# A change to a kernel

A Trainium2 kernel in Tile. Each change is traced through the code before it is run; then its result is given, and at the end why.

## The inputs

From the reference program:

~~~python
D_MODEL = 1024
BATCH = 1
SEQ = 1024
DEPTH = 1
RET_HEADS = 4
RET_DK = 256
RET_DV = 512
RET_CHUNK = 128
RET_QK_W = RET_HEADS * RET_DK
RET_V_W = RET_HEADS * RET_DV
ATT_GROUPS = ((128, 1), (512, 4), (2048, 16))
N_ATT_GROUPS = len(ATT_GROUPS)
ATT_HEADS_PER_GROUP = 4
ATT_HEAD_DIM = 128
ATT_GROUP_W = ATT_HEADS_PER_GROUP * ATT_HEAD_DIM
N_ATT_HEADS = N_ATT_GROUPS * ATT_HEADS_PER_GROUP
REL_BUCKETS = 32
REL_MAX_DIST = 2048
D_FF = 4 * D_MODEL
N_BRANCHES = 2
RMS_EPS = 1e-6
GN_EPS = 1e-5
ROPE_BASE = 10000.0
IN_SIZES = ([RET_QK_W, RET_QK_W, RET_V_W, RET_V_W]
            + [ATT_GROUP_W] * (3 * N_ATT_GROUPS)
            + [D_MODEL] * N_BRANCHES)
IN_COLS = sum(IN_SIZES)
IN_OFFSETS = [sum(IN_SIZES[:i + 1]) for i in range(len(IN_SIZES) - 1)]
kernel_name = "hybrid_retention_dilated_attn_block"
_drawn_inputs = setup_inputs
def setup_inputs(seed: int = 0) -> dict:
    key = jax.random.key(seed)
    ks = jax.random.split(key, 18)
    nrm = jax.random.normal
    f32 = jnp.float32
    return {
        "x": nrm(ks[0], (BATCH, SEQ, D_MODEL), f32),
        "c": nrm(ks[1], (BATCH, D_MODEL), f32),
        "w_ada": nrm(ks[2], (DEPTH, D_MODEL, 6 * D_MODEL), f32) * D_MODEL ** -0.5,
        "b_ada": nrm(ks[3], (DEPTH, 6 * D_MODEL), f32) * 0.02,
        "norm1_g": 1.0 + 0.02 * nrm(ks[4], (DEPTH, D_MODEL), f32),
        "w_in": nrm(ks[5], (DEPTH, D_MODEL, IN_COLS), f32) * D_MODEL ** -0.5,
        "rel_bias": nrm(ks[6], (REL_BUCKETS, N_ATT_HEADS), f32) * 0.5,
        "ret_gn_g": 1.0 + 0.02 * nrm(ks[7], (DEPTH, RET_V_W), f32),
        "ret_gn_b": 0.02 * nrm(ks[8], (DEPTH, RET_V_W), f32),
        "w_ret_out": nrm(ks[9], (DEPTH, RET_V_W, D_MODEL), f32) * RET_V_W ** -0.5,
        "w_att_out": nrm(ks[10], (DEPTH, ATT_GROUP_W, D_MODEL), f32) * ATT_GROUP_W ** -0.5,
        "w_o": nrm(ks[11], (DEPTH, D_MODEL, D_MODEL), f32) * D_MODEL ** -0.5,
        "norm2_g": 1.0 + 0.02 * nrm(ks[12], (DEPTH, D_MODEL), f32),
        "w_ff1": nrm(ks[13], (DEPTH, D_MODEL, D_FF), f32) * D_MODEL ** -0.5,
        "w_ff2": nrm(ks[14], (DEPTH, D_FF, D_MODEL), f32) * D_FF ** -0.5,
        "norm_f_g": 1.0 + 0.02 * nrm(ks[15], (D_MODEL,), f32),
    }
def setup_inputs(seed=0):
    import zlib
    import numpy as np
    out = dict(_drawn_inputs(seed))
    spreads = {}
    factors = {'norm1_g': 5.291,
     'ret_gn_g': 21.418,
     'ret_gn_b': 21.525,
     'norm2_g': 13.749,
     'norm_f_g': 21.063,
     'rel_bias': 14.762}
    for name, (base, spread) in spreads.items():
        noise = np.random.default_rng([zlib.crc32(name.encode()), seed]).standard_normal(out[name].shape)
        drawn = base * np.exp(spread * noise) if base else spread * noise
        out[name] = __import__('jax').numpy.asarray(drawn.astype(out[name].dtype))
    for name, factor in factors.items():
        out[name] = (out[name] * factor).astype(out[name].dtype)
    return out
~~~

## The kernel

This version passes the check below. Parts that the changes do not touch are left out, as marked.

~~~python
import itertools
import math
from contextlib import ExitStack
import numpy as np
import concourse.bass as bass
import concourse.tile as tile
from concourse import mybir
from concourse._compat import with_exitstack
F32 = mybir.dt.float32
F32R = mybir.dt.float32r
AF = mybir.ActivationFunctionType
ALU = mybir.AluOpType
AX = mybir.AxisListType
P = 128
D = 1024
S = 1024
NK = D // P
H = 4
C = 128
NC = S // C
DV = 512
# ... lines 22 to 28 left out
GATES = tuple(i for i in range(16) if not any(i in c for c in COVER))
# ... lines 30 to 34 left out
CS_ONE = 140
CS_MH = 141
CS_W = 149
# ... lines 38 to 43 left out
VC_W = 104
class Steps:
# ... lines 46 to 50 left out
        self.marks.append(sum(len(loads) for loads, _, _ in self.steps))
    def add(self, body, loads=(), manual=False):
        self.steps.append((list(loads), body, manual))
    def run(self, pre):
# ... lines 55 to 62 left out
                raw = self.pool.tile([P, 1024], F32, tag="raw", name=f"raw{i}")
# ... lines 64 to 99 left out
        for s, (loads, body, manual) in enumerate(self.steps):
            prepare(s, len(loads))
            mine = weights_of(s)
            args = [r for r in results[s] if r is not None]
# ... lines 104 to 111 left out
def block_kernel(ctx, tc, io, stop=None, dbg=None):
    nc = tc.nc
    ctx.enter_context(tc.manual_schedule())
    def fv(t):
        return t.bitcast(F32)
    dram = ctx.enter_context(tc.tile_pool(name="dram", bufs=1, space=bass.MemoryType.DRAM))
    cst = ctx.enter_context(tc.tile_pool(name="cst", bufs=1))
    wraw = ctx.enter_context(tc.tile_pool(name="wraw", bufs=3))
    whl = ctx.enter_context(tc.tile_pool(name="whl", bufs=3))
# ... lines 121 to 132 left out
    def ps_s(name, shape=(P, 512)):
        return PS["p"].tile(list(shape), F32, tag="s", bufs=PS["n"], name=name)
    vec = cst.tile([P, VC_W], F32, name="vec")
    ct = cst.tile([P, CS_W], F32, name="ct")
    mods = cst.tile([P, 48], F32, name="mods")
# ... lines 138 to 145 left out
    ones = ct[:, CS_ONE:CS_ONE + 1]
    mhalf = ct[:, CS_MH:CS_MH + 8]
    SH1, SC1, G1, SH2, SC2, G2 = (8 * i for i in range(6))
    steps = Steps(nc, wraw, 3)
    def split_w(raw):
        hi = whl.tile([P, 1024], F32R, tag="wh", name=raw.name + "h")
        lo = whl.tile([P, 1024], F32R, tag="wl", name=raw.name + "l")
# ... lines 153 to 156 left out
    def mm3(outs, w, xs, first, last, skip=False):
        wh, wl = w
        for o, (xh, xl) in zip(outs, xs):
            nc.tensor.matmul(o, wl, xh, start=first, stop=False, skip_group_check=skip)
        for o, (xh, xl) in zip(outs, xs):
            nc.tensor.matmul(o, wh, xl, start=False, stop=False, skip_group_check=skip)
        for o, (xh, xl) in zip(outs, xs):
            nc.tensor.matmul(o, wh, xh, start=False, stop=last, skip_group_check=skip)
    def wk(w, k):
        return w[0][:, k * P:(k + 1) * P], w[1][:, k * P:(k + 1) * P]
    ORDER = ("11", "s1", "s3", "s2", "12", "22", "s4")
    OPERAND = {"11": "11", "12": "21", "s1": "t1", "s2": "t2", "s3": "t3", "22": "t4", "s4": "22"}
    BANK = {"11": 0, "12": 0, "s1": 1, "s4": 1, "s2": 2, "s3": 3, "22": 3}
    class Blocks:
# ... lines 171 to 175 left out
        def prep(self, *items):
            for q, n in items:
                b11, b12 = self.raw[q, 1][:, :512], self.raw[q, 1][:, 512:]
                b21, b22 = self.raw[q, 2][:, :512], self.raw[q, 2][:, 512:]
                if self.low and self.low[:2] == (q, {"s2": "s1", "s4": "s2"}.get(n)):
                    self.flush()
                if n[0] == "s":
                    if n == "s1":
                        self.s[q] = self.sums(f"{self.name}s{q}")
                    src = self.s[q][:, int(n == "s3")]
                    x, y = {"s1": (b21, b22), "s2": (src, b11), "s3": (b21, b11), "s4": (src, b12)}[n]
                    nc.vector.tensor_add(src, x, y)
                else:
                    src = {"11": b11, "12": b12, "22": b22}[n]
                kind = self.slots.pop(0)
                t = self.place(kind, f"{self.name}w{q}{n}")
                nc.scalar.copy(t[:, :512], src)
                self.flush()
                self.low = q, n, t, src
                self.w[q, n] = t, kind
        def flush(self):
            if self.low:
                _, _, t, src = self.low
                self.low = None
                nc.vector.tensor_sub(t[:, 512:], src, fv(t[:, :512]))
        def mm(self, q, n, ms=range(4)):
            if self.low and self.low[:2] == (q, n):
                self.flush()
            bank = BANK[n]
# ... lines 205 to 213 left out
        def post(self, q, n):
# ... lines 215 to 232 left out
        def run(self, items, sums, before=lambda q, n: None, after=lambda q, n: None, ahead=lambda q, n: False,
                rate=lambda q: 9, between=lambda q, n: None):
# ... lines 235 to 250 left out
    r0 = ExitStack()
    right0 = r0.enter_context(tc.tile_pool(name="right0", bufs=1, side="right"))
# ... lines 253 to 260 left out
    decay = right0.tile([P, H * C], F32, name="decay")
    cs = right0.tile([P, 2, S], F32, name="cossin")
    x_ctx = ExitStack()
    xpool = x_ctx.enter_context(tc.tile_pool(name="xpool", bufs=1, reuse_waits="tile"))
    def x4(name, dt=F32):
        return xpool.tile([P, 1024], dt, tag="x", bufs=26, name=name)
    xt, rb1 = [], []
# ... lines 268 to 272 left out
    def ada_load(i):
        early[i] = x4(f"em{i}")
        nc.sync.dma_start(early[i], io["w_ada"][i])
    def rstd_rows(acc, name, pool, meanwhile=None, more=()):
# ... lines 277 to 279 left out
        for i, t in enumerate(accs):
            for b in range(nb):
                nc.tensor.matmul(ss[:, b:b + 1], t[:, b * P:(b + 1) * P], ones, start=i == 0 and (b == 0 or not more),
                                 stop=i + 1 == len(accs), skip_group_check=bool(more))
        if meanwhile:
            meanwhile()
        return rstd_of(ss[:, :nb], name, pool)
    def rstd_of(ss, name, pool):
        nb = ss.shape[1]
        rs = pool.tile([P, 8], F32, tag="rs", bufs=2, name=name + "rs")
        nc.vector.tensor_scalar(rs[:, :nb], ss, 1.0 / D, RMS_EPS, op0=ALU.mult, op1=ALU.add)
        nc.gpsimd.tensor_tensor(rs[:, :nb], rs[:, :nb], mhalf[:, :nb], op=ALU.pow)
        return rs
    def rstd_bcast(rs, b0, nb, name):
        rb = ps_s(name + "rb")
        for b in range(nb):
            nc.tensor.matmul(rb[:, b * P:(b + 1) * P], rs[:, b0 + b:b0 + b + 1].to_broadcast([P, P]),
                             ident, start=True, stop=True)
        return rb[:, :nb * P]
    bs1 = xpool.tile([P, NK], F32, name="bs1")
# ... lines 300 to 308 stand in the diff
        limits = iter(limits)
        first["release"] = lambda: issue(next(limits))
    def late_low(f=None):
        if first["lows"]:
            first["lows"].pop()()
        if f:
            first["lows"].append(f)
    def plain_split(k, ts):
        nc.scalar.mul(hh[k][:, ts], xt[k][:, ts], a1[:, k:k + 1])
    def plain_low(k):
        nc.vector.scalar_tensor_tensor(hl[k], xt[k], a1[:, k:k + 1], fv(hh[k]), op0=ALU.mult, op1=ALU.subtract)
    def scale_mod(k):
        mod1(k, (SC1,))
        nc.vector.scalar_tensor_tensor(a1[:, k:k + 1], mods[:, SC1 + k:SC1 + k + 1], bs1[:, k:k + 1],
                                       vec[:, VC_N1 + k:VC_N1 + k + 1], op0=ALU.add, op1=ALU.mult)
    def shift_mod(k):
        mod1(k, (SH1,))
        sh = mods[:, SH1 + k:SH1 + k + 1]
        nc.vector.tensor_add(sh, sh, vec[:, VC_BADA + SH1 + k:VC_BADA + SH1 + k + 1])
    def h_scale(k, j):
        t = xt[k][:, 512 * j:512 * j + 512]
        nc.vector.scalar_tensor_tensor(t, t, a1[:, k:k + 1], rb1[0][:, 512 * j:512 * j + 512],
                                       op0=ALU.mult, op1=ALU.mult)
    def h_split(k, j):
        ts, sh = slice(512 * j, 512 * j + 512), mods[:, SH1 + k:SH1 + k + 1]
        t, hi, lo = xt[k][:, ts], hh[k][:, ts], hl[k][:, ts]
        nc.scalar.activation(hi, t, AF.Identity, bias=sh)
        late_low(lambda: nc.vector.scalar_tensor_tensor(lo, t, sh, fv(hi), op0=ALU.add, op1=ALU.subtract))
    def bias_rows(g):
        ps = ps_s(f"pb{g}")[:12, :384]
# ... lines 339 to 341 left out
    def bias_out(g):
        nc.sync.dma_start(brow_d[g], bias_cut(rows, g)[:12])
        for a in range(4):
            src = brow_d[g][4 * g + a:4 * g + a + 1]
            nc.sync.dma_start(bias_d[g][a], src.to_broadcast([P, 384]))
# ... lines 347 to 351 left out
    def mod_prep(i):
        def prep(raw):
            nc.vector.scalar_tensor_tensor(raw, raw, 1.0, cb, op0=ALU.mult, op1=ALU.mult,
                                           accum_out=mods[:, i:i + 1])
            nc.vector.tensor_add(mods[:, i:i + 1], mods[:, i:i + 1], vec[:, VC_BADA + i:VC_BADA + i + 1])
# ... lines 357 to 359 left out
    def proj_mm(ps, w, ks=range(NK)):
# ... lines 361 to 384 left out
    R = {}
    def open_ret():
        x_ctx.close()
        R["p"] = ret_ctx.enter_context(tc.tile_pool(name="ret", bufs=1, reuse_waits="tile"))
    def etile(name, dt=F32):
        return R["p"].tile([P, 1024], dt, tag="E", bufs=12, name=name)
    y_d = [dram.tile([P, 4, 2, 512], F32, name=f"y{h}") for h in range(H)]
    yt_d = {n: [dram.tile([P, 2, 512], F32, name=f"y{n}{h}") for h in range(H)] for n in ("t1", "t2", "t3", "t4")}
    YB = ("11", "12", "21", "22")
    WN = ("11", "12", "22", "s1", "s2", "s3", "s4")
    wv_d = {n: [dram.tile([P, 1024], F32, name=f"wrv{n}{j}") for j in range(4)] for n in WN}
# ... lines 396 to 402 stand in the diff
            nc.sync.dma_start(d[n][j], io[src][WB[n], j])
            if n == "s3":
                quarter_sums(d, io[src], j)
    def quarter_sums(d, src, j):
        s1, s2, s3, s4 = (d[f"s{i}"][j] for i in (1, 2, 3, 4))
        def add(out, x):
            nc.gpsimd.dma_start(out, x, accum_op=ALU.add, max_dma_last_dim=8192)
        add(s1, src[3, j])
        add(s3, src[0, j])
        nc.gpsimd.dma_start(s2, s1)
        add(s2, src[0, j])
        nc.gpsimd.dma_start(s4, s2)
        add(s4, src[1, j])
    def gn_signs():
        for i, v in enumerate((VC_GNG, VC_GNB)):
            nc.vector.tensor_copy(gnv[i][:, :16], vec[:, v:v + 16])
            nc.vector.tensor_scalar_mul(gnv[i][:, 16:], vec[:, v:v + 16], -1.0)
    def sums_of(h):
        b11, b12, b21, b22 = (y_d[h][:, i] for i in range(4))
        t1, t2, t3, t4 = (yt_d[n][h] for n in ("t1", "t2", "t3", "t4"))
# ... lines 423 to 438 left out
    v_d = [dram.tile([P, NC, 2, DV], F32, name=f"vd{h}") for h in range(H)]
# ... lines 440 to 444 left out
            t = whl.tile([P, 1024], F32, tag="wl", name="qk01").rearrange("p (a b c) -> p a b c", a=2, b=4)
# ... lines 446 to 453 left out
            v = whl.tile([P, 1024], F32R, tag="wh", name="v00").rearrange("p (a b) -> p a b", a=2)
# ... lines 455 to 459 left out
        src = hd["qk", i]
# ... lines 461 to 465 left out
            t = whl.tile([P, 1024], F32R, tag=("wh", "wl")[i], name=f"j{i}")
# ... lines 467 to 483 left out
        ps = ps_s(f"sT{h}{c}")
# ... lines 485 to 535 left out
    def chunk(h, c, ahead, w=None):
# ... lines 537 to 549 left out
        st, sh, sl = R["state"], R["sh"], R["sl"]
# ... lines 551 to 600 left out
        nc.vector.tensor_scalar(on, po, ba[:, 0:1], gr, op0=ALU.subtract, op1=ALU.mult)
# ... lines 602 to 607 left out
    def wsplit(ap):
        return ap, split_w
    va_d = [dram.tile([S, 512], F32, name=f"vad{g}") for g in range(3)]
    aq_d = {(p, g, a): dram.tile([P, S], F32, name=f"aqd{p}{g}{a}") for p in range(2) for g in range(3) for a in range(2)}
    h12_d = [dram.tile([P, 2, 512], F32, name=f"h12d{m}") for m in range(4)]
    xn, wa = [], []
    def x_load(k):
        xt.append(x4(f"xt{k}"))
# ... lines 616 to 622 stand in the diff
        if len(wa) == kk:
            wa.append([x4(f"wv{kk}"), None, None])
        for cs_ in parts:
            nc.sync.dma_start(wa[kk][0][:, cs_], io["w_av"][kk][:, cs_])
    def wa_split(kk, parts=(slice(0, 1024),)):
        if wa[kk][1] is None:
            wa[kk][1:] = [whl.tile([P, 1024], F32R, tag=t, name=f"wv{kk}{t}") for t in ("wh", "wl")]
# ... lines 630 to 666 stand in the diff
        wh, wl = (fv(t) for t in wa[0][1:])
        plain_low(0)
        nc.vector.tensor_sub(wa[0][2][:, H0], wa[0][0][:, H0], wh[:, H0])
        av = [ps_s(f"av{c}") for c in range(NC)]
        def mms(k, parts, cs_=range(NC)):
            w, ws = wa[k // 2][1:], slice((k % 2) * 512, (k % 2) * 512 + 512)
            for c in cs_:
# ... lines 674 to 691 stand in the diff
                    plain_split(k + 1, ts)
                if k % 2 == 1:
                    wa_split((k + 1) // 2)
# ... lines 695 to 703 stand in the diff
                mms(k, [(hh, 1)])
# ... lines 705 to 777 stand in the diff
            return
        if n == "s1":
            nc.scalar.mul(r2, ps, -1.0)
            return
        if n == "22":
            nc.scalar.mul(r1, ps, -1.0)
        elif n == "s3":
            nc.vector.tensor_sub(r2, r2, ps)
        else:
            nc.vector.tensor_add(r1, r1, ps)
        blk = {"12": "11", "s4": "12", "s3": "22", "22": "21"}[n]
# ... lines 789 to 802 stand in the diff
        for i in range(4):
            dst = va_d[0][2 * C * i:2 * C * (i + 1)].rearrange("(a p) x -> p a x", p=P)
            nc.gpsimd.dma_start(dst, t.rearrange("p (a x) -> p a x", a=2), accum_op=ALU.add)
# ... lines 806 to 898 stand in the diff
        XA["11", m] = hh[2 * m][:, :512], hl[2 * m][:, :512]
        XA["21", m] = hh[2 * m + 1][:, :512], hl[2 * m + 1][:, :512]
        XA["22", m] = hh[2 * m + 1][:, 512:], hl[2 * m + 1][:, 512:]
        XA["t4", m] = hh[2 * m][:, 512:], hl[2 * m][:, 512:]
    def sums_of_h(name, ms=range(4)):
        for m in ms:
            k = 2 * m + 1
            e, o = xt[2 * m], xt[k]
            e0, e1, o0, o1 = e[:, :512], e[:, 512:], o[:, :512], o[:, 512:]
            sh = mods[:, SH1 + k:SH1 + k + 1]
            if name == "t1":
                r = e0
                nc.vector.tensor_sub(r, e0, e1)
            elif name == "t3":
                r = e1
                nc.vector.scalar_tensor_tensor(r, e1, dsh1[:, m:m + 1], o1, op0=ALU.add, op1=ALU.subtract)
            elif name == "t2":
                r = e0
                nc.vector.scalar_tensor_tensor(r, o1, sh, e0, op0=ALU.add, op1=ALU.add)
            else:
                r = o0
                if name == "t4s":
                    nc.vector.scalar_tensor_tensor(r, o0, sh, e0, op0=ALU.add, op1=ALU.subtract)
                    continue
            if name != "t4":
                t = x4(f"xa{name}{m}", F32R)
                XA[name, m] = t[:, :512], t[:, 512:]
            hi, lo = XA[name, m]
            nc.scalar.copy(hi, r)
            late_low(lambda lo=lo, r=r, hi=hi: nc.vector.tensor_sub(lo, r, fv(hi)))
# ... lines 929 to 934 left out
    def a_load(q, part):
        pair = PAIRS[q]
        src = io[{"g": "w_gate2", "a": "w_aq"}.get(pair[0]) or f"w_r{pair[1]}"]
        i = 2 * pair[1] + pair[2] if pair[0] == "a" else pair[-1]
        if q == 0 or q % 2 == 0 and part == 2:
            r = x4(f"wa{q}{part}")
        else:
            r = wraw.tile([P, 1024], F32, tag="raw", name=f"wa{q}{part}")
        nc.sync.dma_start(r, src[2 * i + part - 1])
        BA.raw[q, part] = r
    def a_place(kind, name):
        return x4(name, F32R) if kind == "x" else whl.tile([P, 1024], F32R, tag=kind, name=name)
# ... lines 947 to 954 left out
    def a_out(q, n, x, y=None):
# ... lines 956 to 973 left out
        if n in ("12", "21"):
            if pair[0] == "g":
                dst = gate_d[GATES[2 * pair[1] + i]]
            elif pair[0] == "a":
                dst = aq_d[pair[2], pair[1], i]
# ... lines 979 to 994 left out
    gate_d = [dram.tile([P, S], F32, name=f"gated{i}") for i in range(16)]
    BA = Blocks("qa", XA, ["x"] * 4 + ["wh", "wl"] * 3, lambda kind: True, a_place, a_two, a_temps, a_out)
    def queries_keys(ahead):
        a_load(1, 1)
        a_load(1, 2)
        for _ in range(4):
            copy_block()
        sums = [(q, n) for q in range(NA) for n in ORDER][4:]
        def before(q, n):
            if n == ORDER[0] and q + 2 < NA:
                for part in (1, 2):
                    a_load(q + 2, part)
        turns = []
# ... lines 1008 to 1013 stand in the diff
                next(turns[0], None) or None
            if n == ORDER[-1] and PAIRS[q][0] == "r":
                while turns:
                    drain(turns.pop())
                turns.append(rotate(q))
            if q == NA - 1 and n in ("s1", "s4"):
                v_load(n == "s4")
            if q == NA - 1 and n in ("12", "22"):
                v_w(0, int(n == "22"))
                v_low(0, int(n == "22"))
        BA.run([(q, n) for q in range(NA) for n in ORDER], sums, before, after, lambda q, n: n == "s2", lambda q: 1 if q == 0 else 2)
        while turns:
            drain(turns.pop())
# ... lines 1027 to 1037 stand in the diff
            lo = V["w", i, j] = v_place(i, "l", j)
            nc.sync.dma_start(fv(lo), wv_d[n][2 * hp + j])
    def v_w(i, j):
        lo, hi, sign = V["w", i, j], v_place(i, "h", j), float(VPLAN[VSEQ[i][1]][1])
        nc.scalar.activation(hi, fv(lo), AF.Copy, scale=sign)
        V["w", i, j] = hi, lo
        V["low", i, j] = lo, hi, sign
    def v_low(i, j):
        lo, hi, sign = V.pop(("low", i, j))
        if sign > 0:
            nc.vector.tensor_sub(lo, fv(lo), fv(hi))
        else:
            nc.vector.scalar_tensor_tensor(lo, fv(lo), -1.0, fv(hi), op0=ALU.mult, op1=ALU.subtract)
# ... lines 1051 to 1057 stand in the diff
            xh, xl = (t[:, p * P:p * P + P] for t in XA[x, m])
            wh, wl = (t[:, 512 * (m % 2):512 * (m % 2) + 512] for t in V["w", i, m // 2])
            mm3([V["ps", bank, p]], (xh, xl), [(wh, wl)], new and m == 0, m == 3, True)
# ... lines 1061 to 1070 stand in the diff
            nc.scalar.mul(r2, ps, -1.0)
            return
        t = V["r", p].rearrange("p (a b) -> p a b", a=2)
        if n != "s4" and i > len(VSEQ) - 4:
            t = x4(f"vo{i}{p}", F32R).rearrange("p (a b) -> p a b", a=2)
        elif n != "s4":
            t = wraw.tile([P, 2, DV], F32R, tag="raw", name=f"vo{i}{p}")
        if n == "22":
# ... lines 1079 to 1090 stand in the diff
            if i + 2 <= last:
                v_load(i + 2)
            for p in range(4):
                v_mm(i, p)
# ... lines 1095 to 1100 stand in the diff
                        v_low(i + 1, 0)
                if p == 2 and i < last:
                    v_low(i + 1, 1)
                if i == last - 2 and p == 2:
                    fetch(0)
                if i == last - 2 and p == 3:
                    first["release"]()
                if i == last - 1 and p in (1, 2):
                    jit_qk(p - 1)
                if i == last - 1 and p == 3:
                    ahead(2)
                if i == last and p == 0:
# ... lines 1113 to 1115 left out
        v_post(*V["post"].pop())
# ... lines 1117 to 1121 left out
        R["sh"] = R["p"].tile([P, 2, DV], F32R, name="stateh")
        R["sl"] = R["p"].tile([P, 2, DV], F32R, name="statel")
        banks(False)
    steps.add(first_values, manual=True)
    steps.add(more_values, manual=True)
    steps.add(queries_keys, manual=True)
# ... lines 1128 to 1135 left out
    A = {}
    att_ctx = ExitStack()
    right_ctx = ExitStack()
    def open_att():
        ret_ctx.close()
        r0.close()
        A["r1"] = right_ctx.enter_context(tc.tile_pool(name="right1", bufs=1, side="right", reuse_waits="tile"))
        A["p"] = att_ctx.enter_context(tc.tile_pool(name="att", bufs=1, reuse_waits="tile"))
# ... lines 1144 to 1177 left out
    def bias_load(pair):
        bt = A["p"].tile([P, 1280], F32, tag="bias", name=f"bias{pair}")
        A["bias"] = bt
        for g in range(3):
            for a in range(2):
                src = bias_d[g][2 * pair + a]
                if g < 2:
                    dst = bt[:, 512 * g + 256 * a:512 * g + 256 * a + 256]
                    off, w = 127, 256
                else:
                    dst = bt[:, 1024 + 128 * a:1024 + 128 * a + 128]
# ... lines 1189 to 1197 left out
    def q_prep(pair, g, a):
        def prep(raw):
            hi, lo = ring(f"qh{pair}{g}{a}"), ring(f"ql{pair}{g}{a}")
            nc.scalar.mul(hi, raw, QSCALE)
            nc.vector.scalar_tensor_tensor(lo, raw, QSCALE, fv(hi), op0=ALU.mult, op1=ALU.subtract)
            A["q", g, a] = (hi, lo)
        return prep
    def k_split(pair, g, a, ps):
        hi, lo = ring(f"kh{pair}{g}{a}"), ring(f"kl{pair}{g}{a}")
        src, h_, l_ = by_blocks(ps, g), shaped(hi, g), shaped(lo, g)
# ... lines 1208 to 1215 left out
        for bank in SB[g]:
# ... lines 1217 to 1256 left out
        for blk in range(8):
# ... lines 1258 to 1267 left out
        return bass.AP(tensor=t.tensor, offset=t.offset + 512 * o + 256 * pair, ap=ap)
    def v_tile(pair, g, j, n):
        if g == 0:
            return A["r1"].tile([P, S], F32R, tag="att", bufs=8, name=f"{n}{pair}{g}{j}")
# ... lines 1272 to 1276 left out
    def v_split(pair, g, low=True):
# ... lines 1278 to 1285 left out
        hi, lo = A["v", g, j]
# ... lines 1287 to 1299 left out
        return bass.AP(tensor=t.tensor, offset=t.offset, ap=ap)
# ... lines 1301 to 1339 left out
        for blk in range(8):
# ... lines 1341 to 1394 left out
            ah = A["r1"].tile([P, S], F32R, tag="att", bufs=8, name=f"ah{h}")
            al = A["r1"].tile([P, S], F32R, tag="att", bufs=8, name=f"al{h}")
# ... lines 1397 to 1420 left out
    def weave_pv(main, n, pair, *groups):
        parts, waits = sum(4 * len(PT[g]) for g in groups), 2 * len(groups) + 1
# ... lines 1423 to 1494 left out
                t = A["r1"].tile([P, S], F32, tag="att", bufs=8, name=f"g0{i}s")
# ... lines 1496 to 1525 left out
        ps = ps_mm("gate9")
# ... lines 1527 to 1541 left out
    def open_mh():
        hpool_ctx.close()
        G["mh"] = mh_ctx.enter_context(tc.tile_pool(name="mh", bufs=1, reuse_waits="tile"))
# ... lines 1545 to 1547 left out
        sh = mods[:, SH2:SH2 + NK].rearrange("p (m j) -> p m j", j=2)
# ... lines 1549 to 1551 left out
    def k4_mm(ps, w, f, xs, ks=range(4)):
# ... lines 1553 to 1578 left out
    RPLAN = {"11": ("11", -1, "a"), "s1": ("t1", 1, "c"), "s2": ("t2", 1, "a"), "s4": ("22", 1, "c"),
             "s3": ("t3", -1, "a"), "12": ("21", 1, "b"), "22": ("t4", -1, "a")}
    RSEQ = [(n, c) for n in RPLAN for c in range(2)]
    Q = {"ps": {}, "post": [], "last": [], "todo": []}
# ... lines 1583 to 1623 left out
        return A["r1"].tile([P, 1024], F32R, tag="att", bufs=8, name=name)
    def r_w(i, s):
        lo, hi = Q["w", i, s], r_place(i, "h", s)
# ... lines 1627 to 1631 left out
        bank = RPLAN[n][2]
        new = n in ("11", "s1", "12") and c == 0
        if new and bank != "c":
            Q["ps", bank, p] = ps_s(f"ro{bank}{p}")
        hi, lo = Q["w", i, p // 2]
# ... lines 1637 to 1640 left out
        ps = Q["ps", RPLAN[n][2], p]
# ... lines 1642 to 1648 left out
        dst = {"11": e[:, :512], "12": e[:, :512], "s2": e[:, 512:], "s4": e[:, 512:]}.get(n)
# ... lines 1650 to 1667 left out
            nc.vector.scalar_tensor_tensor(ga, Q["ps", "a", p], -1.0, ga, op0=ALU.mult, op1=ALU.mult)
# ... lines 1669 to 1677 left out
            t = A["r1"].tile([P, S], F32R, tag="att", bufs=8, name=f"m{i}{hf}")
# ... lines 1679 to 1727 left out
    steps.add(ret_out, manual=True)
    def x1_load(f, src=None):
# ... lines 1730 to 1805 left out
            t = wraw.tile([P, 1024], F32, tag="raw", name=f"w1r{q}{part}")
# ... lines 1807 to 1809 left out
        BF.raw[q, part] = t
    def f_place(kind, name):
        if kind[:3] == "att":
            return A["r1"].tile([P, 1024], F32R, tag="att", bufs=8, name=name)
        if kind == "g1":
            return G["p"].tile([P, 1024], F32R, tag="g1", bufs=8, name=name)
        return whl.tile([P, 1024], F32R, tag=kind, name=name)
# ... lines 1817 to 1842 left out
        r = A["r1"].tile([P, 2, 512], F32, tag="att", bufs=8, name=f"as{q}{part}")
# ... lines 1844 to 1854 left out
    def x_split(name, m, src, pool, tag, bufs, k=None):
# ... lines 1856 to 1864 left out
        sh = mods[:, SH2 + k:SH2 + k + 1]
        nc.scalar.activation(hi, src, AF.Identity, bias=sh)
# ... lines 1867 to 1885 left out
        BF.ps[0][0] = t
        BF.mm(1, "12")
        low = None
# ... lines 1889 to 1933 left out
        low = t4(0)
        BF.post(0, "s2")
        low()
        low = t4(1)
        BF.post(1, "s2")
        low()
        low = t4(2)
# ... lines 1941 to 1952 left out
        BF.ps[2][0] = t
# ... lines 1954 to 1987 left out
    PLAN = {"11": (0, "a", "11", 1), "s1": (3, "c", "22", -1), "s2": (4, "a", "12", 1), "s4": (2, "c", "12", 1),
# ... lines 1989 to 1996 left out
                A["r1"].tile([P, S], F32R, tag="att", bufs=8, name=name + "l"))
# ... lines 1998 to 2018 left out
            lo = A["r1"].tile([P, S], F32R, tag="att", bufs=8, name=f"b{i}{j}l")
# ... lines 2020 to 2022 left out
        lo = B["x", i, j]
        hi = G["p"].tile([P, S], F32R, tag="g1", bufs=8, name=f"b{i}{j}h")
# ... lines 2025 to 2040 left out
            nc.vector.tensor_add(src, *{"s1": (b21, b22), "s2": (src, b11), "s4": (src, b12)}[n])
        else:
            src = {"11": b11, "12": b12, "22": b22}[n]
        hi, lo = mh(f"w2h{i}{p}"), mh(f"w2l{i}{p}")
# ... lines 2045 to 2048 left out
        bank = PLAN[n][1]
        if n in ("11", "s1", "12"):
            B["ps", bank, p] = ps_s(f"f2{bank}{i}{p}")
        ps, (wh, wl) = B["ps", bank, p], B["w", i, p]
# ... lines 2053 to 2056 left out
        _, bank, (r, t), sign = PLAN[SEQ[i][1]]
# ... lines 2058 to 2060 left out
        nc.vector.scalar_tensor_tensor(x, B["ps", bank, p], g, x, op0=ALU.mult, op1=ALU.add)
# ... lines 2062 to 2106 left out
        def prep(raw):
            hi, lo = b_tiles(f"a{t}")
            nc.scalar.copy(hi, raw)
            nc.vector.tensor_sub(lo, raw, fv(hi))
            M["a", t] = (hi, lo)
# ... lines 2112 to 2126 left out
        def prep(raw):
            for f in range(2):
                src = raw[:, 512 * f:512 * f + 512]
                hi, lo = mh(f"wlh{j}{f}"), mh(f"wll{j}{f}")
                nc.scalar.copy(hi, src)
                nc.vector.tensor_sub(lo, src, fv(hi))
                WL[2 * j + f] = (hi, lo)
# ... lines 2134 to 2198 left out
    steps.add(ff1, manual=True)
    steps.add(ff2_blocks, manual=True)
# ... lines 2201 to 2237 left out
    kk = 1024 // width
# ... lines 2239 to 2247 left out
    cossin = np.stack([np.cos(ang), np.sin(ang)], axis=1).astype(f)
    cst = np.zeros((P, CS_W), f)
    decay = np.zeros((P, H * C), f)
# ... lines 2251 to 2275 left out
def pack(x, c, w_ada, b_ada, norm1_g, w_in, rel_bias, ret_gn_g, ret_gn_b,
         w_ret_out, w_att_out, w_o, norm2_g, w_ff1, w_ff2, norm_f_g):
    A = np.asarray
# ... lines 2279 to 2314 left out
    arrays, io = {}, {}
    for name, a in packed.items():
        arrays[f"in_{name}_dram"] = a
        io[name] = nc.dram_tensor(f"in_{name}_dram", a.shape, mybir.dt.from_np(a.dtype), kind="ExternalInput").ap()
# ... lines 2319 to 2324 left out
~~~

## The check

Each version is built for the chip and then run in the instruction-level simulator with its race detector on. The run must end, and the outputs must be finite and agree with the reference within bounds. A version can fail by a data race, a semaphore race, a deadlock, NaN or inf, wrong values, a read of memory that it has not written, or a refusal by the build. The simulator fills memory that was never written with NaN and refuses most reads of bytes that still belong to an earlier tile. Tile gives a tile its slot at its first write; tiles of one tag take their slots in the order in which the code first writes them, while other ready work may be reordered; a deadlock over slots is found when the kernel is built.

## Change 1, to the kernel above

~~~diff
--- before.py
+++ after.py
@@ -300,9 +300,7 @@
     rel = xpool.tile([P, 12], F32, name="rel")
     dsh1 = xpool.tile([P, NK // 2], F32, name="dsh1")
     ss1 = xpool.tile([P, NK], F32, name="ss1")
-    rsn = xpool.tile([P, NC], F32, name="rsn")
     first = {"lows": []}
-    rs_d = dram.tile([1, S], F32, name="rsd")
     def bias_cut(t, g):
         return t[0][:, 384 * g:384 * g + 384] if g < 2 else t[1][:, :384]
     def startup(issue, prepare, limits):
@@ -396,7 +394,8 @@
     ws_d = {n: [dram.tile([P, 1024], F32, name=f"wro{n}{j}") for j in range(4)] for n in WN}
     WB = {"s1": 2, "s3": 2, "11": 0, "12": 1, "22": 3}
     copies = [(d, src, n, j) for d, src in ((wv_d, "w_rv"), (ws_d, "w_ret_out"))
-              for ns in (("s1", "s3"), ("11",), ("12",), ("22",)) for j in range(4) for n in ns]
+              for ns in (("s1", "s3"), ("11",), ("12",), ("22",)) for j in range(4) for n in ns
+              if src != "w_rv" or n not in ("11", "12")]
     def copy_block():
         if copies:
             d, src, n, j = copies.pop(0)
@@ -616,7 +615,7 @@
         nc.sync.dma_start(xt[k], io["xT"][k])
     def xn_load(b):
         xn.append(x4(f"xn{b}"))
-        nc.sync.dma_start(xn[b], io["x"].rearrange("c p d -> (c p) d").rearrange("(p b) d -> b p d", b=NC)[b])
+        nc.sync.dma_start(xn[b], io["x"][b])
     def xn_square(b):
         nc.scalar.activation(xn[b], xn[b], AF.Square, accum_out=ss1[:, b:b + 1])
     def wa_load(kk, parts=(slice(0, 1024),)):
@@ -630,37 +629,35 @@
         raw, hi, lo = wa[kk]
         for cs_ in parts:
             nc.scalar.copy(hi[:, cs_], raw[:, cs_])
-            if kk > 0:
-                nc.gpsimd.tensor_sub(lo[:, cs_], raw[:, cs_], fv(hi[:, cs_]))
     def first_values(ahead):
         H0, H1 = slice(0, 512), slice(512, 1024)
+        nc.sync.dma_start(vec, io["vec"])
         nc.sync.dma_start(cb, io["c"].to_broadcast([P, D]))
         nc.scalar.dma_start(rel[:32], io["rel_bias"])
         for g in range(3):
             nc.scalar.dma_start(bias_cut(onehot, g)[:33], io["onehot"][:, 384 * g:384 * g + 384])
-        nc.scalar.dma_start(vec, io["vec"])
-        nc.gpsimd.dma_start(ct, io["cst"])
+        nc.scalar.dma_start(ct, io["cst"])
         nc.vector.memset(rel[32:33], 1.0)
         loads = []
         for k in range(NK):
+            loads += [(xn_load, b) for b in {3: (0, 1, 2), 4: (3, 4), 5: (5,), 6: (6, 7)}.get(k, ())]
             loads += [(ada_load, SC1 + k), (x_load, k)]
             if k == 0:
                 loads.append((wa_load, 0, (H0, H1)))
             if k in (2, 4, 6):
                 loads.append((wa_load, k // 2))
-            loads += [(xn_load, b) for b in {3: (0, 1, 2, 3), 4: (4, 5), 5: (6, 7)}.get(k, ())]
         loads += [(ada_load, SH1 + k) for k in (0, 2, 4, 6)] + [(u_load, 0)]
-        loads += [(ada_load, SH1 + k) for k in (1, 3, 5, 7)]
+        loads += [(ada_load, SH1 + k) for k in (1, 3, 5, 7)] + [(u_load, 1)]
         def more(n):
             for f, *args in [loads.pop(0) for _ in loads[:n]]:
                 f(*args)
         more(17)
         nc.scalar.activation(cb, cb, AF.Silu)
-        wa_split(0, (H0,))
         nc.vector.tensor_scalar_add(bs1, vec[:, VC_BADA + SC1:VC_BADA + SC1 + NK], 1.0)
         for g in range(3):
             bias_rows(g)
         scale_mod(0)
+        wa_split(0, (H0,))
         plain_split(0, H0)
         plain_split(0, H1)
         wa_split(0, (H1,))
@@ -674,18 +671,11 @@
                 for x, j in parts:
                     nc.tensor.matmul(av[c], x[k][:, c * C:(c + 1) * C], w[j][:, ws], start=k == 0 and (x, j) == (hh, 0),
                                      stop=k == NK - 1 and (x, j) == (hl, 0), skip_group_check=True)
+        squares = {2: (0, 1, 2), 3: (3, 4), 4: (5,), 5: (6, 7)}
         for k in range(NK):
-            more((2, 3, 4, 5, 6, 9, 0, 0)[k])
-            for b in {2: (0, 1), 3: (2, 3), 4: (4, 5), 5: (6, 7)}.get(k, ()):
+            more((2, 3, 4, 5, 6, 9, 2, 0)[k])
+            for b in squares.get(k, ()):
                 xn_square(b)
-            if k == 5:
-                rs = rstd_of(ss1, "n1", xpool)
-                rb1.append(x4("rb1"))
-                nc.gpsimd.dma_start(rs_d.rearrange("o (p b) -> (o p) b", b=NC), rs)
-                nc.gpsimd.dma_start(rb1[0], rs_d.to_broadcast([P, S]))
-                for j in (0, 4):
-                    src = bass.AP(tensor=rs_d.tensor, offset=rs_d.offset + P * j, ap=[[1, P], [P, 4]])
-                    nc.gpsimd.dma_start(rsn[:, j:j + 4], src)
             if k + 1 < NK:
                 scale_mod(k + 1)
                 for ts in (H0, H1):
@@ -695,9 +685,12 @@
                 plain_low(k + 1)
                 if k == 0:
                     nc.vector.tensor_sub(wa[0][2][:, H1], wa[0][0][:, H1], wh[:, H1])
-            if k == 6:
-                for m in range(4):
-                    shift_mod(2 * m)
+                if k % 2 == 1:
+                    raw, hi, lo = wa[(k + 1) // 2]
+                    nc.vector.tensor_sub(lo, raw, fv(hi))
+            if k == 5:
+                rs = rstd_of(ss1, "n1", xpool)
+                rb1.append(x4("rb1"))
             if k == 0:
                 mms(k, [(hh, 0)])
                 mms(k, [(hl, 0)])
@@ -705,73 +698,96 @@
             elif k < NK - 1:
                 mms(k, [(hh, 1), (hh, 0)])
                 mms(k, [(hl, 0)])
-            if k == 6:
-                for m in range(4):
-                    h_scale(2 * m, 0)
-                    h_split(2 * m, 0)
-                u_w(0, 0, "pool")
-                u_w(0, 1, "pool")
-                late_low()
+        for m in range(4):
+            shift_mod(2 * m)
+        u_w(0, 0)
+        u_w(0, 1)
+        late_low()
         for c in range(NC):
             mms(NK - 1, [(hh, 1), (hh, 0), (hl, 0)], [c])
             if c % 2 == 0:
                 t = x4(f"avo{c}")
             o = t[:, DV * (c % 2):DV * (c % 2) + DV]
-            nc.scalar.mul(o, av[c], rsn[:, c:c + 1])
+            nc.scalar.mul(o, av[c], rs[:, c:c + 1])
             nc.sync.dma_start(va_d[0][c * C:(c + 1) * C], o)
+            if c in (3, 5):
+                j = (c - 3) // 2
+                nc.scalar.copy(rb1[0][:, 512 * j:512 * j + 512], rstd_bcast(rs, 4 * j, 4, f"n1{j}"))
+            if c == 3:
+                h_scale(0, 0)
+                h_split(0, 0)
+        for m in range(1, 4):
+            h_scale(2 * m, 0)
+            h_split(2 * m, 0)
+        late_low()
     UPLAN = {"11": ("11", 1, "a"), "12": ("21", 1, "b"), "s1": ("t1", 1, "c"), "s2": ("t2", -1, "a"),
              "s4": ("22", 1, "c"), "s3": ("t3", -1, "a"), "22": ("t4", -1, "a")}
-    USEQ = list(UPLAN)
+    USEQ = [("r0", "11"), ("r1", "11"), ("r0", "12"), ("r1", "12")] + [("av", n) for n in UPLAN]
     U = {}
+    m11_d = [dram.tile([P, 4, 512], F32, name=f"m11d{hp}") for hp in range(2)]
     def u_place(i, part, j):
         name = f"uw{part}{i}{j}"
         return whl.tile([P, 1024], F32R, tag="w" + part, name=name) if i % 2 == 0 else x4(name, F32R)
-    def u_raw(dst, blk, j):
-        nc.sync.dma_start(dst, io["w_av2"][("11", "12", "21", "22").index(blk), j])
+    def u_block(i, blk, j):
+        s, b = USEQ[i][0], ("11", "12", "21", "22").index(blk)
+        return io["w_av2"][b, j] if s == "av" else io["w_rv"][b, 2 * int(s[1]) + j]
     def u_load(i):
-        n = USEQ[i]
+        n = USEQ[i][1]
         for j in range(2):
-            if n in ("s1", "s3"):
-                U["sum", n == "s3", j] = t = x4(f"usum{i}{j}")
-                u_raw(t, "21", j)
+            if i == 1:
+                t = x4(f"ur{i}{j}")
+            elif i in (3, 5, 9):
+                t = whl.tile([P, 1024], F32, tag=("wh", "wl")[j], name=f"ur{i}{j}")
+            else:
+                t = wraw.tile([P, 1024], F32, tag="raw", name=f"ur{i}{j}")
+            U["raw", i, j] = t
+            nc.sync.dma_start(t, u_block(i, "21" if n in ("s1", "s3") else n, j))
+    def u_add(i):
+        n = USEQ[i][1]
         for j in range(2):
-            if i == 0:
-                U["more", i, j] = x4(f"uraw{j}")
-            else:
-                U["more", i, j] = whl.tile([P, 1024], F32, tag=("wh", "wl")[j], name=f"um{i}{j}")
-            u_raw(U["more", i, j], {"s1": "22", "s2": "11", "s4": "12", "s3": "11"}.get(n, n), j)
-    def u_sum(i):
-        for j in range(2):
-            s = U["sum", USEQ[i] == "s3", j]
-            nc.gpsimd.tensor_add(s, s, U["more", i, j])
-    def u_w(i, j, low="dve"):
-        n = USEQ[i]
-        sign = float(UPLAN[n][1])
-        src = U["sum", n == "s3", j] if n[0] == "s" else U["more", i, j]
+            if n in ("s2", "s4"):
+                U["raw", i, j] = U["raw", i - 1, j]
+            nc.gpsimd.dma_start(U["raw", i, j], u_block(i, {"s1": "22", "s2": "11", "s4": "12", "s3": "11"}[n], j),
+                                accum_op=ALU.add, max_dma_last_dim=8192)
+    def u_w(i, j):
+        sign, src = float(UPLAN[USEQ[i][1]][1]), U["raw", i, j]
         hi, lo = u_place(i, "h", j), u_place(i, "l", j)
         nc.scalar.activation(hi, src, AF.Copy, scale=sign)
         U["w", i, j] = hi, lo
-        if low == "pool":
-            nc.gpsimd.tensor_sub(lo, src, fv(hi))
-        elif sign > 0:
+        if sign > 0:
             late_low(lambda: nc.vector.tensor_sub(lo, src, fv(hi)))
         else:
             late_low(lambda: nc.vector.scalar_tensor_tensor(lo, src, -1.0, fv(hi), op0=ALU.mult, op1=ALU.subtract))
     def u_mm(i, p, ms=range(4)):
-        n = USEQ[i]
+        s, n = USEQ[i]
         x, _, bank = UPLAN[n]
-        new = n in ("11", "12", "s1")
+        new = n in ("11", "s1") or (s, n) == ("av", "12")
+        bank = s, "a" if s != "av" and n == "12" else bank, p
         if new and ms[0] == 0:
-            U["ps", bank, p] = ps_s(f"u{bank}{p}")
+            U["ps", bank] = ps_s("u" + "".join(map(str, bank)))
         for m in ms:
             xh, xl = (t[:, p * P:p * P + P] for t in XA[x, m])
             wh, wl = (t[:, 512 * (m % 2):512 * (m % 2) + 512] for t in U["w", i, m // 2])
-            mm3([U["ps", bank, p]], (xh, xl), [(wh, wl)], new and m == 0, m == 3, True)
+            mm3([U["ps", bank]], (xh, xl), [(wh, wl)], new and m == 0, m == 3, True)
     def u_post(i, p):
-        n = USEQ[i]
-        ps = U["ps", UPLAN[n][2], p]
+        s, n = USEQ[i]
+        if s != "av":
+            ps, hp = U["ps", (s, "a", p)], int(s[1])
+            if n == "11":
+                if p % 2 == 0:
+                    U["m", s] = x4(f"um{s}{p}")
+                t = U["m", s][:, 512 * (p % 2):512 * (p % 2) + 512]
+                nc.scalar.copy(t, ps)
+                nc.sync.dma_start(m11_d[hp][:, p], t)
+                return
+            t = x4(f"uo{s}{p}", F32R).rearrange("p (a b) -> p a b", a=2)
+            nc.scalar.copy(t[:, 0], ps)
+            nc.vector.tensor_sub(t[:, 1], ps, fv(t[:, 0]))
+            nc.sync.dma_start(v_d[2 * hp][:, p], fv(t))
+            return
+        ps = U["ps", (s, UPLAN[n][2], p)]
         if n == "11":
-            U["r", p] = wraw.tile([P, 1024], F32, tag="raw", name=f"ur{p}") if p < 3 else x4(f"ur{p}")
+            U["r", p] = x4(f"ur{p}")
         r1, r2 = (U["r", p][:, 512 * j:512 * j + 512] for j in range(2))
         if n in ("11", "s2"):
             nc.scalar.copy(r1, ps)
@@ -789,14 +805,14 @@
         c = p + 4 * (int(blk[1]) - 1)
         nc.sync.dma_start(va_d[int(blk[0])][c * C:(c + 1) * C], r2 if n == "s3" else r1)
     def shift_rows(k):
-        t = wa[k // 2][0][:, 512 * (k % 2):512 * (k % 2) + 512]
-        nc.gpsimd.tensor_scalar_mul(t, t, mods[:, SH1 + k:SH1 + k + 1])
-    def shift_sum(kk):
-        nc.gpsimd.tensor_add(wa[0][0], wa[0][0], wa[kk][0])
+        t, sh = wa[k // 2][0][:, 512 * (k % 2):512 * (k % 2) + 512], mods[:, SH1 + k:SH1 + k + 1]
+        if k == 0:
+            nc.vector.tensor_scalar_mul(decay, t, sh)
+        else:
+            nc.vector.scalar_tensor_tensor(decay, t, sh, decay, op0=ALU.mult, op1=ALU.add)
     def shift_out():
         ps = ps_s("shw")
-        for j in range(2):
-            nc.tensor.matmul(ps, ones.to_broadcast([P, P]), wa[0][0][:, 512 * j:512 * j + 512], start=j == 0, stop=j == 1)
+        nc.tensor.matmul(ps, ones.to_broadcast([P, P]), decay, start=True, stop=True)
         t = x4("shw")
         for j in range(2):
             nc.scalar.copy(t[:, 512 * j:512 * j + 512], ps)
@@ -806,93 +822,87 @@
     def more_values(ahead):
         last = len(USEQ) - 1
         post = []
-        for i, n in enumerate(USEQ):
+        def ready(*fs):
+            for f, *args in fs:
+                f(*args)
+        for i, (s, n) in enumerate(USEQ):
+            if i in (0, 1, 2, 3, 8):
+                u_load(i + 2)
+            if i == 4:
+                u_load(6)
+                u_add(6)
+            if i == 5:
+                u_load(9)
+                u_add(9)
+            if i in (6, 7):
+                u_add(i + 1)
             if i == 0:
-                u_load(1)
-            if n == "11":
+                for m in range(4):
+                    for p in range(4):
+                        u_mm(0, p, [m])
                 u_w(1, 0)
                 u_w(1, 1)
                 for m in range(4):
-                    u_mm(0, 0, [m])
-                    u_mm(0, 1, [m])
-                    u_mm(0, 2, [m])
-                    u_mm(0, 3, [m])
-                    for k in range(2 * m + 1, 2 * m + 2):
-                        shift_mod(k)
-                        h_scale(k, 0)
-                        h_split(k, 0)
-                        shift_rows(k - 1)
+                    shift_mod(2 * m + 1)
                 late_low()
-                u_load(2)
-                for p in range(4):
-                    u_post(0, p)
+                for m in range(4):
+                    shift_rows(2 * m)
+                post = [(0, p) for p in range(4)]
                 sh = mods[:, SH1:SH1 + NK].rearrange("p (m j) -> p m j", j=2)
                 nc.vector.tensor_sub(dsh1, sh[:, :, 0], sh[:, :, 1])
-                for m in range(4):
-                    h_scale(2 * m, 1)
-                u_sum(2)
-                for k in (1, 3, 5, 7):
-                    shift_rows(k)
-                for kk in (1, 2, 3):
-                    shift_sum(kk)
-                for g in range(3):
-                    bias_out(g)
                 continue
             for p in range(4):
                 u_mm(i, p)
-                if post:
-                    u_post(*post.pop())
+                if i == 1:
+                    u_post(*post.pop(0))
+                elif post:
+                    u_post(*post.pop(0))
                 post.append((i, p))
-                if p == 0 and n[0] != "2" and USEQ[i + 1][0] == "s" and i > 1:
-                    u_sum(i + 1)
-                if p == 1 and i + 2 <= last:
-                    u_load(i + 2)
-                if n == "12":
+                if i == 1:
+                    h_scale(2 * p + 1, 0)
+                    h_split(2 * p + 1, 0)
+                elif i == 2:
+                    h_scale(2 * p, 1)
+                    shift_rows(2 * p + 1)
+                elif i == 3:
                     sums_of_h("t1", [p])
-                    if p > 1:
-                        u_w(2, p - 2)
-                    if p == 3:
-                        late_low()
-                        for m in range(4):
-                            h_scale(2 * m + 1, 1)
-                elif n == "s1":
+                elif i == 4:
+                    h_scale(2 * p + 1, 1)
+                elif i == 5:
                     sums_of_h("t2", [p])
-                    if p > 1:
-                        u_w(3, p - 2)
-                    if p == 3:
-                        late_low()
-                elif n == "s2":
+                elif i == 6:
                     h_split(2 * p + 1, 1)
-                    if p > 1:
-                        u_w(4, p - 2)
+                    sums_of_h("t4s", [p])
+                elif i == 7:
                     h_split(2 * p, 1)
-                    sums_of_h("t4s", [p])
-                    if p == 3:
-                        late_low()
+                    sums_of_h("t3", [p])
+                elif i == 8:
+                    if p == 0:
                         for m in range(4):
                             nc.sync.dma_start(h12_d[m][:, 0], fv(hh[2 * m][:, 512:]))
                             nc.sync.dma_start(h12_d[m][:, 1], fv(hl[2 * m][:, 512:]))
-                elif n == "s4":
-                    sums_of_h("t3", [p])
-                    if p > 1:
-                        u_w(5, p - 2)
+                    if p > 0:
+                        sums_of_h("t4", [p - 1])
+                elif i == 9:
+                    if p == 0:
+                        sums_of_h("t4", [3])
+                        nc.sync.dma_start(cs, io["cossin"])
+                    if p == 1:
+                        late_low()
+                        a_load(0, 1)
+                        a_load(0, 2)
+                elif i == last:
+                    BA.prep((0, ORDER[p]))
+                if i < last and p > 1:
+                    u_w(i + 1, p - 2)
                     if p == 3:
                         late_low()
-                        nc.sync.dma_start(cs, io["cossin"])
-                        nc.sync.dma_start(decay, io["decay"])
-                        a_load(0, 1)
-                        a_load(0, 2)
-                elif n == "s3":
-                    sums_of_h("t4", [p])
-                    if p > 1:
-                        u_w(6, p - 2)
-                    if p == 3:
-                        late_low()
-                        shift_out()
-                elif n == "22":
-                    BA.prep((0, ORDER[p]))
-                    if p == 3:
-                        BA.flush()
+                if i == 2 and p == 3:
+                    for g in range(3):
+                        bias_out(g)
+                if i == last and p == 0:
+                    shift_out()
+        BA.flush()
         u_post(*post.pop())
     XA = {}
     for m in range(4):
@@ -1008,6 +1018,8 @@
         def after(q, n):
             if q == 0 and n == "22":
                 gn_signs()
+            if q == 0 and n == "22":
+                nc.sync.dma_start(decay, io["decay"])
             if n in ("s1", "s2", "12"):
                 copy_block()
             if turns:
@@ -1027,11 +1039,11 @@
         values(ahead)
     VPLAN = {"11": ("11", 1, "a"), "12": ("21", 1, "b"), "s1": ("t1", 1, "c"), "s2": ("t2", -1, "a"),
              "s3": ("t3", -1, "a"), "22": ("t4", -1, "a"), "s4": ("22", 1, "c")}
-    VSEQ = [(hp, n) for hp in range(2) for n in VPLAN]
+    VSEQ = [(hp, n) for hp in range(2) for n in VPLAN if n not in ("11", "12")]
     V = {"post": []}
     def v_place(i, part, j):
         name = f"vw{part}{i}{j}"
-        return whl.tile([P, 1024], F32R, tag="w" + part, name=name) if i % 3 == 1 and i < 13 else x4(name, F32R)
+        return whl.tile([P, 1024], F32R, tag="w" + part, name=name) if i % 3 == 1 else x4(name, F32R)
     def v_load(i):
         hp, n = VSEQ[i]
         for j in range(2):
@@ -1051,7 +1063,7 @@
     def v_mm(i, p):
         hp, n = VSEQ[i]
         x, _, bank = VPLAN[n]
-        new = n in ("11", "12", "s1")
+        new = n == "s1"
         if new:
             V["ps", bank, p] = ps_s(f"v{bank}{hp}{p}")
         for m in range(4):
@@ -1061,10 +1073,10 @@
     def v_post(i, p):
         hp, n = VSEQ[i]
         ps = V["ps", VPLAN[n][2], p]
-        if n == "11":
+        if n == "s1":
             V["r", p] = x4(f"vr{hp}{p}", F32R)
         r1, r2 = (fv(V["r", p])[:, 512 * j:512 * j + 512] for j in range(2))
-        if n in ("11", "s2"):
+        if n == "s2":
             nc.scalar.copy(r1, ps)
             return
         if n == "s1":
@@ -1079,12 +1091,18 @@
             nc.scalar.mul(t[:, 0], ps, -1.0)
             nc.vector.scalar_tensor_tensor(t[:, 1], ps, -1.0, fv(t[:, 0]), op0=ALU.mult, op1=ALU.subtract)
         else:
-            src, dst = {"12": (r1, r1), "s3": (r2, r2), "s4": (r1, r2)}[n]
+            src, dst = {"s3": (r2, r2), "s4": (r1, r2)}[n]
             (nc.vector.tensor_sub if n == "s3" else nc.vector.tensor_add)(dst, src, ps)
             nc.scalar.copy(t[:, 0], dst)
             nc.vector.tensor_sub(t[:, 1], dst, fv(t[:, 0]))
-        blk = {"12": "11", "s4": "12", "s3": "22", "22": "21"}[n]
+        blk = {"s4": "12", "s3": "22", "22": "21"}[n]
         nc.sync.dma_start(v_d[2 * hp + int(blk[0]) - 1][:, p + 4 * (int(blk[1]) - 1)], fv(t))
+    def v_base(hp, p):
+        if p % 2 == 0:
+            V["m", hp] = x4(f"vm{hp}{p}")
+            nc.sync.dma_start(V["m", hp].rearrange("p (a b) -> p a b", a=2), m11_d[hp][:, p:p + 2])
+        V["ps", "a", p] = ps_s(f"va{hp}{p}")
+        nc.scalar.copy(V["ps", "a", p], V["m", hp][:, 512 * (p % 2):512 * (p % 2) + 512])
     def values(ahead):
         last = len(VSEQ) - 1
         for i, (hp, n) in enumerate(VSEQ):
@@ -1095,6 +1113,10 @@
                 if V["post"]:
                     v_post(*V["post"].pop())
                 V["post"].append((i, p))
+                if n == "s1" and p > 0:
+                    v_base(hp, p - 1)
+                if n == "s2" and p == 0:
+                    v_base(hp, 3)
                 if p < 2 and i < last:
                     v_w(i + 1, p)
                     if p:
~~~

### Trace

1. Hunks in order.
 - rsn and rs_d go.
 - `copies` drops w_rv blocks 11 and 12.
 - `xn_load` reads `io["x"][b]`.
 - `wa_split` loses its Pool subtraction.
 - first_values: the vec and ct queues, the load order, square timing, where the wa lows are made, and rs applied directly, with `rb1` from `rstd_bcast`.
 - USEQ grows to 11 entries, with new `m11_d`, `u_add` and PSUM keys (s, bank, p).
 - shift_rows accumulates in `decay`; shift_out uses one matmul.
 - more_values: new loop and posting queue.
 - queries_keys reloads `decay`.
 - VSEQ drops 11 and 12; `v_base` seeds PSUM by ScalarE.

2. Row statistics. Does `rs[:, c]` belong to token c*128+p? `xn[b]` is chunk b, and `accum_out=ss1[:, b:b + 1]` puts the chunk in column b. So `rs[:, c:c + 1]` scales the rows of av[c] correctly. `rstd_bcast` forms sum over k of rs[k]·ident[k,n], which is rs[n]: the broadcast row is right as well.

3. Load counts. Entries per k are 3, 2, 3, 5, 5, 3, 5, 2, making 28; the tail adds 4+1+4+1, so 38. `more(17)` ends after x_load(4). At k=0 two more bring wa 2 and xn 5; at k=1 three bring ada 5, x 5 and xn 6. Squares at k=2 use xn 0..2, already loaded. Cumulative draws reach 17+2+3+4+5+6=37 by k=4 and cover everything at k=5, before the xn 7 square. wa 3 is loaded before `wa_split(3)` at k=5. The order holds.

4. wa lows. `raw, hi, lo = wa[(k + 1) // 2]` on odd k, after the split. `mms(k+1, ...)` of the next trip only needs hi, and `ws` picks half a tile; for k=1, 3 and 5 this names wa 1, 2, 3. At k=7 the `if k + 1 < NK` block is skipped, so the index never becomes 4. Closed.

5. `decay` as scratch. Row 0 comes from `tensor_scalar_mul(decay, t, sh)` and later rows add to it. Rows 0, 2, 4, 6 go at i=0 and the odd ones at i=2 after `shift_mod(2 * m + 1)`. shift_out reads it at i=10, p=0, and the table is loaded afterwards in `after(0, "22")`, in code order a tracked write-after-read. Each name is written first.

6. The PSUM seed in `v_base`. ScalarE copies m11 into bank a, and s2 runs there with `new` false. By the Trainium skill's PSUM page, a matmul without first_mm adds where the written bit is set and overwrites where it is clear; a ScalarE write does not alter it. Is the bit set? The printed prior users of the tag near that point (u banks, shw, V's c banks) write all 512 columns. The Blocks code that last used the banks is partly left out, so this is an open risk, not a finding. The write is fp32, legal for ScalarE.

7. The posting queue in more_values. At i=0: `post = [(0, p) for p in range(4)]`, then `continue`. Length 4. At i=1, each p does `u_mm(1, p)`, `u_post(*post.pop(0))`, `post.append((i, p))`: one out, one in, length 4, ending as (1,0)..(1,3). At i=2 the `elif post` branch also takes one and adds one: u_post(1,p) and append (2,p). So the lag is four entries for the whole loop; previously it was one.

8. Does a lag of four fit the banks at the start? r0 11 is posted at i=1 before `u_mm(2, p)` adds to the same bank; r1 11 is posted at i=2 before `u_mm(3, p)`. At i=4, av bank a takes r0's four slots (posted at i=3); at i=5 bank b takes r1's (posted at i=4). At i=6, c0 is first written when a0..a3 and b0..b3 hold all eight banks, and `u_post(5, 0)` is coded after `u_mm(6, 0)`. That post depends only on earlier work, so it is ready work that may run ahead while PE waits. A cycle is not shown, though the margin of one slot has gone.

9. Middle trips. s2 (i=7) adds to bank a after u_post(4,p) at i=5; s4 (i=8) adds to c after u_post(6,p) at i=7; s3 (i=9) adds to a after u_post(7,p) at i=8. These hold.

10. Last trip, i=10, "22", bank a. The order per p is `u_mm(10, p)`, then `u_post(9, p)`. s3 also uses bank a, so its post `nc.vector.tensor_sub(r2, r2, ps)` reads the sum after the "22" products have been added. The earlier lag posted s3 for p before "22" touched that bank. Block 22 in va_d[2] rows 512..1023 is therefore wrong on every schedule, since the dependencies follow code order.

11. The drain. After i=10 the queue holds (10,0), (10,1), (10,2), (10,3). The tail is `BA.flush()` and a single `u_post(*post.pop())`, which takes (10,3). Is there another drain? None stands in the hunk, and `post` is local to more_values. So u_post(10,0..2) never runs.

12. What those would write: n="22" maps to blk "21", `c = p + 0`, `va_d[2][c * C:(c + 1) * C]`. Chunks 0, 1, 2, that is rows 0..383 of va_d[2], have no other printed writer: "12" writes va_d[1] chunks 0..3, s4 va_d[1] chunks 4..7, s3 va_d[2] chunks 4..7, and the printed accumulate in shift_out goes to `va_d[0]`. Group 2's attention values come from va_d[2]; the load itself is partly left out, but its result is needed for all 1024 keys. Those rows are unwritten DRAM, filled with NaN.

13. Remaining places. `u_add` at i=4 and 5 issues its Pool accumulate into tiles loaded just before; Tile orders it after the load. The dropped copies are matched by VSEQ omitting 11 and 12, and `v_d[2*hp][:, p]` is now written from i=2 and 3 posts (at i=3 and 4), which the queue does reach. `m11_d[hp]` gets all four p before `v_base` reads it.

14. Weighing. The lost posts are certain and leave rows 0..383 of va_d[2] unwritten; the read of them meets NaN. The mis-timed s3 post is equally certain but finite, so the unwritten read should show first. NaN named as such is the nearest alternative; a slot deadlock at i=6 is less likely. The forecast is a failure by a read of memory never written.

Verdict before the run: it reads memory that it has not written, or goes out of bounds (chance of passing: 4 in 100).

### Result

The version produced NaN or inf.

~~~text
NonfiniteError: vad2_215 has 49152 nan elements, 37.5%
~~~

## Trying a fix

Steps 10 to 12 found it: `vad2_215`'s 49152 elements, 37.5%, match 384 of 1024 keys. The queue must return to one entry before bank reuse. At `i == 7`, another printed slip: "t3" overwrites `e1` before the pending `h_split` low reads it; flush first.

~~~diff
--- before.py
+++ after.py
@@ -856,6 +856,7 @@
                 if i == 1:
                     u_post(*post.pop(0))
-                elif post:
-                    u_post(*post.pop(0))
+                else:
+                    while post:
+                        u_post(*post.pop(0))
                 post.append((i, p))
                 if i == 1:
@@ -876,4 +877,5 @@
                 elif i == 7:
                     h_split(2 * p, 1)
+                    late_low()
                     sums_of_h("t3", [p])
                 elif i == 8:
~~~

From `i == 2` one entry stays queued, so s3 is posted before "22" reaches its bank and the tail takes (10, 3), the only one left. The first drain posts four r1 results together; the "x" tiles by the printed lines stay within 26. The added flush keeps the even low halves right. The main remaining risk is `v_base`, whose PSUM seed depends on written bits that left-out lines leave behind. Chance of passing: 77 in 100.

The patched version passed the check.

The run confirms that the patched version passes; it was not run on a chip. It shows neither hunk alone to be needed. The patch cures the fault. It gives up the four-entry lag from `i == 2` and, at `i == 7`, the low part's deferral; passing "t3" an earlier `p` would keep that. "must return to one entry before bank reuse" is too strong: three suffice for the banks, one for the tail. "within 26" guesses at left-out lines.

## Why change 1 failed

A queue that pops one and appends one keeps its length, so a single post at the end is enough only for a lag of one, which the kernel had before the change. On a chip, by the code, attention would take whatever the DRAM held in those rows (not run); the NaN filling is the simulator's. The second rule: deferred work reads its operands when it is issued, so it has to come before code that overwrites them.

The trace in hindsight. Steps 7, 10, 11 and 12 hold. Step 14 expected a refused read; the check reported NaN.

Step 4 is false: "only needs hi". `mms(k, [(hh, 1), (hh, 0)])` also takes w[1], the low part, which the odd trip writes earlier.

Step 10's fault follows from the code, and the patched version lacks it, because it posts (9,p) before `u_mm(10, p)` for every p. No run isolates it.

The trace missed the fault at i=7, which step 13 does not look at. The deferred low part of `h_split(2 * p, 1)` would be finite but wrong, so the NaN report could not show it. No run isolates this fault either.

Step 8's deadlock doubt rested on a guess about reordering; the run reached a NaN report, so the build found no deadlock. Step 6 rested on left-out lines; the patched version keeps `v_base` and passes, which settles nothing about a chip.

To carry over. When a deferred-work queue is primed with several entries, count what remains after the last trip against what the tail drains, and check that no post now follows the next accumulation into its PSUM bank and that no deferred read now follows an overwrite of its operand.
